# A change to a kernel

A Trainium2 kernel in raw Bass. Each change is traced through the code before it is run; then its result is given, and at the end why.

## The inputs

From the reference program:

~~~python
D_MODEL = 1024
BATCH = 1
SEQ = 256
DEPTH = 1
D_MIX = D_MODEL
D_MLSTM = D_MIX // 2
D_DIFF = D_MIX - D_MLSTM
ML_HEADS = 4
ML_HD = D_MLSTM // ML_HEADS
CONV_W = 4
CHUNK = 128
DA_HEADS = 4
DA_VD = D_DIFF // DA_HEADS
DA_QD = DA_VD // 2
Q_BLOCK = 128
REL_BUCKETS = 32
REL_MAX_DIST = 128
N_GROUPS = 4
EXP_PER_GROUP = 8
N_EXPERTS = N_GROUPS * EXP_PER_GROUP
TOP_K_FINE = 2
D_FF_EXP = 512
EPS = 1e-6
SUBLN_EPS = 1e-5
IN_COLS = 3 * D_MLSTM + 3 * D_DIFF
DEPTH_2 = 2
PLE_DIM = 256
D_FF = 2816
ROPE_THETA = 10000.0
RET_THETA = 10000.0
N_NORMS = 7
A_HEADS = 4
A_DK = 128
A_DV = 128
A_CHUNK = 64
B_Q_HEADS = 8
B_KV_HEADS = 2
B_HEAD_DIM = 64
B_WINDOW = 128
B_BLOCK = 128
C_HEADS = 4
C_DK = 256
C_DV = 512
C_CHUNK = 128
N_EVEN = (DEPTH_2 + 1) // 2
N_ODD = DEPTH_2 // 2
A_KW = A_HEADS * A_DK
A_VW = A_HEADS * A_DV
B_QW = B_Q_HEADS * B_HEAD_DIM
B_KW = B_KV_HEADS * B_HEAD_DIM
EVEN_IN = 2 * A_KW + 2 * A_VW + B_QW + 2 * B_KW
EVEN_OUT = A_VW + B_QW
C_KW = C_HEADS * C_DK
def setup_inputs(seed=0):
    out = dict(first_inputs(seed))
    for name, value in second_inputs(seed + 1).items():
        if name != "x":
            out[name + "_2"] = value
    return out
def setup_inputs(seed=0):
    import zlib
    import numpy as np
    out = dict(_drawn_inputs(seed))
    spreads = {}
    factors = {'b_rg': 3.401,
     'b_re': 3.521,
     'hgrn_lb_2': 6.872,
     'conv_b': 5.058,
     'm_norm_g': 3.312,
     'm_skip': 12.664,
     'da_norm_g': 2.976,
     'norm2_g': 2.815}
    for name, (base, spread) in spreads.items():
        noise = np.random.default_rng([zlib.crc32(name.encode()), seed]).standard_normal(out[name].shape)
        drawn = base * np.exp(spread * noise) if base else spread * noise
        out[name] = __import__('jax').numpy.asarray(drawn.astype(out[name].dtype))
    for name, factor in factors.items():
        out[name] = (out[name] * factor).astype(out[name].dtype)
    return out
~~~

## The kernel

This version passes the check below. Parts that the changes do not touch are left out, as marked.

~~~python
from contextlib import ExitStack
import numpy as np
import concourse.bass as bass
from concourse import mybir
ALU = mybir.AluOpType
ACT = mybir.ActivationFunctionType
F32 = mybir.dt.float32
F32R = mybir.dt.float32r
I32 = mybir.dt.int32
AX = mybir.AxisListType.X
P = 128
T = 256
NT = T // P
D = 1024
KC = D // P
UNIT = 2048
RING = 6
NH = 4
FF = 2816
FB = FF // 256
E = 32
CAP = 64
ROUNDS = T // CAP
BIG = 1.0e6
NEG = -1.0e30
EPS = 1e-6
SUBLN_EPS = 1e-5
LAM0 = 0.8 - 0.6
TWO_PI = 6.283185307179586
COLS = {}
def _table(entries):
    parts, at = [], 0
    for name, a in entries:
        a = np.asarray(a, np.float32)
        full = np.zeros((P, a.shape[1]), np.float32)
        full[:a.shape[0]] = a
        COLS[name] = (at, a.shape[1])
        at += a.shape[1]
        parts.append(full)
    return np.concatenate(parts, axis=1)
def _tables():
    i = np.arange(P)
    j = np.arange(2 * P)
    upto = (i[:, None] <= i[None, :]).astype(np.float32)
    always = _table([
        ("ident", np.eye(P)),
        ("mask3", np.concatenate([upto, np.ones((P, P)), upto], axis=1)),
# ... lines 48 to 53 stand in the diff
    large = 16 + (np.log(np.maximum(n, 1).astype(np.float32) / 16) / np.float32(np.log(8.0)) * 16).astype(np.int32)
    buckets = np.zeros((33, 384), np.float32)
    buckets[np.where(n < 16, n, np.minimum(large, 31)), m] = 1.0
    buckets[32, m] = m > T - 1
    first = _table([(f"sel{h}", (np.arange(NH)[:, None] == h) * np.ones((1, P))) for h in range(NH)]
                   + [("buckets", buckets), ("flip", np.eye(P)[::-1])])
    dist = i[:, None] + P - j[None, :]
    band = np.where((dist >= 0) & (dist < P), 0.0, NEG)
    rot = np.zeros((P, P), np.float32)
    for f in range(P):
        rot[f + 32 if f % 64 < 32 else f - 32, f] = -1.0 if f % 64 < 32 else 1.0
    dup = [(np.arange(P)[:, None] == 64 * g + i[None, :] % 64) for g in range(2)]
    second = _table([
        ("band3", np.concatenate([band[:, P:], band], axis=1)),
        ("rot", rot), ("dup0", dup[0]), ("dup1", dup[1]),
        ("duprot0", rot[:, i % 64]), ("duprot1", rot[:, 64 + i % 64]),
        ("freq_b", (10000.0 ** (-np.arange(0, 64, 2, dtype=np.float32) / np.float32(64)))[i % 32][:, None]),
        ("freq_c", (10000.0 ** (-np.linspace(0.0, 1.0, P, dtype=np.float32)))[:, None]),
    ])
    return always, first, second
def _decays():
    lg = np.log1p(-np.exp2(-5.0 - np.arange(NH, dtype=np.float32))).astype(np.float32)
    d = (np.arange(T)[None, :] - np.arange(P)[:, None]).astype(np.float32)
    out = np.where(d[None] >= 0, np.exp(np.maximum(d, 0.0)[None] * lg[:, None, None]), 0.0) / 16.0
# ... lines 78 to 84 stand in the diff
    scratch_dram = nc.dram_tensor("bias_rows", (NH, 384), F32, kind="Internal").ap()
    ctx = ExitStack()
    with ctx:
        def sb(name, shape, dt=F32):
            return ctx.enter_context(nc.sbuf_tensor(name, shape, dt))
        signals = {}
        def sig(name):
            if name not in signals:
                signals[name] = ctx.enter_context(nc.semaphore(name))
            return signals[name]
        ring_at = (nc.sbuf_base + 31) // 32 * 32
        raw = sb("raw", [P, RING, UNIT])
        wl = nc.alloc_sbuf_tensor_at("wl", [P, RING, UNIT], F32R, offset=ring_at)
        wh = sb("wh", [P, RING, UNIT], F32R)
        mring = nc.alloc_sbuf_tensor_at("mring", [P, 2 * RING + 4, UNIT], F32, offset=ring_at)
        aa = sb("aa", [P, 16, 2, T], F32R)
        ah, al = aa[:, :, 0, :], aa[:, :, 1, :]
        x = sb("x", [P, NT, D])
        arena_at = (nc.sbuf_base + 31) // 32 * 32
        arena = sb("arena", [P, 12288])
        scr = sb("scr", [P, 2048])
        cA = sb("cA", [P, ALWAYS.shape[1]])
        cB = sb("cB", [P, SECOND.shape[1]])
        gb = sb("gb", [P, D])
        vrow = gb[:, 0:256]
        vcol = sb("vcol", [P, 256])
        sm = sb("sm", [P, 176])
        nrounds_i = sb("nrounds_i", [1, 8], I32)
        acc = ctx.enter_context(nc.psum_tensor("acc", [P, 4, 512], F32))
        pw = ctx.enter_context(nc.psum_tensor("pw", [P, 4, 512], F32))
        def two(ap):
            return ap.rearrange("p (c t) -> p c t", c=2)
        def cst(name):
            c0, n = COLS[name]
            if name in ALWAYS_NAMES:
                return cA[:, c0:c0 + n]
            return cB[:, c0:c0 + n]
        ident = cst("ident")
        rd = ah[:, :, :].bitcast(F32)
        pF = arena[:, 0:5120]
        F_C, F_V, F_Z, F_Q, F_K = 0, 1024, 2048, 3072, 4096
        vd = arena[:, 5120:6144].rearrange("p (t n) -> p t n", t=NT)
        cact = arena[:, 6144:7168]
# ... lines 128 to 139 stand in the diff
        btile = gb[:, :].rearrange("p (h j) -> p h j", h=NH)
        gbias = sm[:, 0:2]
        lamq = sm[:, 2:6]
        relb = sm[:, 6:10]
        brow = arena[:, 11368:11752]
        gu = arena[:, 0:512]
        hid = arena[:, 512:1024].rearrange("p (e c s) -> p e c s", e=2, c=4)
        sel = arena[:, 1536:1792].rearrange("p (t e s) -> p t e s", t=NT, e=2)
        gate_now = arena[:, 1792:1796].rearrange("p (t e) -> p t e", t=NT)
        selT = nc.alloc_sbuf_tensor_at("selT", [P, T], F32R, offset=arena_at + 4 * 2048)
        y_hi = nc.alloc_sbuf_tensor_at("y_hi", [P, D], F32R, offset=arena_at + 4 * 6144)
        y_lo = nc.alloc_sbuf_tensor_at("y_lo", [P, D], F32R, offset=arena_at + 4 * 7168)
        slot_gate = sm[:, 56:57]
        gate_all = arena[:, 2560:2820].rearrange("p (t e) -> p t e", t=NT)
        pos_all = arena[:, 2820:3080].rearrange("p (t e) -> p t e", t=NT)
        wr = arena[:, 3080:3368].rearrange("p (c g) -> p c g", g=36)
        br = arena[:, 3368:3404]
        rt = arena[:, 3404:4096]
        h2 = arena[:, 4096:6144].rearrange("p (t k f) -> p t k f", t=NT, k=KC)
        h2T = arena[:, 6144:8192].rearrange("p (c t) -> p c t", c=KC)
        masks = rt[:, 264:328].rearrange("p (t e) -> p t e", t=NT)
        gate_tok, hid_rows = (scr[:, k:k + 512].rearrange("p (t n) -> p t n", t=NT) for k in (0, 1024))
        silu_s = arena[:, 8192:8448].rearrange("p (c s) -> p c s", c=4)
        held = (arena[:, 10240:12288], scr[:, :])
        xg = arena[:, 8704:9728].rearrange("p (k s) -> p k s", k=KC)
        zr = ctx.enter_context(nc.sbuf_tensor("zr", [P, P], F32R))
        sinks = sm[:, 160:168]
# ... lines 167 to 199 left out
        M_SLOT = [4, 5, 10, 11, 0, 6, 1, 7, 2, 8, 3, 9]
# ... lines 201 to 217 left out
            def more(self, name, n=1):
                self.seen[name] = self.seen.get(name, 0) + n
                self.eng.wait_ge(sig(name), self.seen[name])
# ... lines 221 to 236 left out
        def _(sp):
            w = Waits(sp)
            def load(ep, u, src, it=0, shape="p k n -> p (k n)"):
# ... lines 240 to 242 left out
                slot = u % RING
                k = src.shape[1]
                dst = raw[:, slot, :].rearrange("p (k n) -> p k n", k=k)
                sp.dma_start(dst[:, :, 0:src.shape[2]], src).then_inc(sig(f"{ep}_landed{slot}"), 16)
# ... lines 247 to 253 left out
            def expert_unit(n, x, dst_slot=None, landed="m_landed"):
                if n < 8:
                    wt = (a["w_eg"], a["w_eu"])[n % 2]
                    k0 = 4 * (n % 4 // 2)
                    src = wt[0, bass.ds(x, 1)].rearrange("o (p k) n -> p (o k) n", k=KC)[:, k0:k0 + 4, :]
                else:
                    k0 = 2 * ((n - 8) // 2)
                    src = a["w_ed"][0, bass.ds(x, 1)].rearrange("o (p k) n -> p (o k) n", k=4)[:, k0:k0 + 2, :]
                slot = M_SLOT[n] if dst_slot is None else dst_slot
                space = held[n] if dst_slot == "held" else mring[:, slot, :]
                dst = space.rearrange("p (k n) -> p k n", k=src.shape[1])
                sp.dma_start(dst, src).then_inc(sig(f"{landed}{n}"), 16)
# ... lines 266 to 341 left out
                        load("b", u + 2, w2v[:, bass.ds(it * 2 + par, 1)].rearrange("p o k n -> p (o k) n"), it)
                load("b", u0 + 32, rows_unit(w2, 20))
            for l in range(2):
                ffn(l, 1)
                if l == 0:
                    w1, w2 = a["even_w_in_2"][0], a["even_w_out_2"][0]
                else:
                    w1, w2 = a["odd_w_in_2"][0], a["odd_w_out_2"][0]
                for j in range(UB[(l, "mix_out")] - UB[(l, "mix_in")]):
                    load("b", UB[(l, "mix_in")] + j, cols_unit(w1, (ODD_ORDER if l else EVEN_ORDER)[j] * 256))
                for j in range(UB[(l, "ffn2")] - UB[(l, "mix_out")]):
                    load("b", UB[(l, "mix_out")] + j, rows_unit(w2, 2 * j if l else (2 * j + 4) % 8))
                ffn(l, 2)
                load("b", UB[(l, "ple_proj")], rows_unit(a["ple_w_proj_2"][l], 0))
                for j in range(4):
                    load("b", UB[(l, "ple_gate")] + j, rows_unit(a["ple_w_gate_2"][l], 2 * j))
            for t in range(NT):
                for half in range(2):
                    sp.wait_ge(sig("out_ready"), 2 * t + half + 1)
                    part = slice(half * 512, (half + 1) * 512)
                    sp.dma_start(out_v[:, t, part], x[:, t, part]).then_inc(sig("out_stored"), 16)
            sp.wait_ge(sig("out_stored"), 64)
        @block.gpsimd
        def _(pool):
            w = Waits(pool)
            def small(dst, src, name):
                pool.dma_start(dst, src, allow_slow_non_contiguous=True).then_inc(sig(name), 16)
# ... lines 369 to 374 stand in the diff
            small(vrow[112:120, 0:128], a["norm1_g"].rearrange("l (c p) -> (l c) p", p=P), "gain_rows")
            small(vrow[V_CW:V_CW + 16, 128:256], a["conv_w"].rearrange("l j (c p) -> (l j c) p", p=P), "rows")
            small(vrow[V_CB:V_CB + 4, 128:256], a["conv_b"].rearrange("l (c p) -> (l c) p", p=P), "rows")
            small(vrow[V_MG:V_MG + 4, 128:256], a["m_norm_g"].rearrange("l (c p) -> (l c) p", p=P), "rows")
            small(vrow[V_SK:V_SK + 4, 128:256], a["m_skip"].rearrange("l (c p) -> (l c) p", p=P), "rows")
            small(vrow[V_DA:V_DA + 1, 128:256], a["da_norm_g"], "rows")
            small(vrow[V_LB:V_LB + 8, 128:256], a["hgrn_lb_2"].rearrange("l (c p) -> (l c) p", p=P), "rows")
            small(vrow[V_HG:V_HG + 1, 128:256], a["hgrn_onorm_g_2"], "rows")
            small(vrow[V_RG:V_RG + 4, 128:256], a["ret_onorm_g_2"].rearrange("l (c p) -> (l c) p", p=P), "rows")
            pool.wait_ge(sig("a_landed1"), 16)
# ... lines 385 to 391 stand in the diff
            small(relb[0:32, :], a["rel_bias"], "relb")
            w.more("bias_rows")
            pool.dma_start(scratch_dram, brow[0:NH, :]).then_inc(sig("bias_stored"), 16)
            pool.wait_ge(sig("bias_stored"), 16)
            small(btile, bass.AP(scratch_dram.tensor, 0, [[1, P], [384, NH], [1, T]]), "btile")
            w.more("btile_used")
            gain(a["norm2_g"], 0)
            small(wr[:, :, 0:4], a["w_rg"][0].rearrange("(p c) g -> p c g", c=KC), "router")
            small(wr[:, :, 4:36], a["w_re"][0].rearrange("(p c) g j -> p c (g j)", c=KC), "router")
            small(br[:, 0:4], bass.AP(a["b_rg"].tensor, 0, [[0, P], [1, 4]]), "router")
            small(br[:, 4:36], bass.AP(a["b_re"].tensor, 0, [[0, P], [1, 32]]), "router")
            w.more("gain_free")
            gain(a["normf_g"], 0)
            small(cB[:, :], a["consts_second"], "consts")
            for l in range(2):
                w.more("gain_free")
                gain(a["norm_g_2"], (l * 7 + 1) * D)
                if l == 0:
                    pos_dst = arena[:, 7168:7424].bitcast(I32)
                else:
                    pos_dst = scr[:, 512:768].bitcast(I32)
                w.more("pos_space")
                small(pos_dst, bass.AP(a["positions_2"].tensor, 0, [[0, P], [1, T]]), "pos")
                if l == 0:
                    small(sinks, bass.AP(a["attn_sinks_2"].tensor, 0, [[0, P], [1, 8]]), "pos")
                else:
                    small(cB[:, 0:DECAYS.shape[1]], a["decays"], "pos")
# ... lines 419 to 428 left out
                small(arena[:, 2048:2560].rearrange("p (t n) -> p t n", t=NT),
# ... lines 430 to 433 left out
        def _(pe):
            w = Waits(pe)
            def mm(out, lhs, rhs, start=True, stop=True):
                return pe.matmul(out, lhs, rhs, start=start, stop=stop, skip_group_check=True)
# ... lines 438 to 530 left out
            for t in range(NT):
                w.more("xn_ready")
                for c in range(KC):
                    last = pe.transpose(turned_at(c, t * P, (t + 1) * P), xn[:, t, c * P:(c + 1) * P], ident)
                    if t == 0 and c == KC - 1:
                        w.more("gain_rows", 32)
                        pe.transpose(acc[:, 2, 0:P], vrow[:, 0:P], ident).then_inc(sig("gains_turned"), 1)
# ... lines 538 to 566 left out
            def turn_heads(src, dst):
                w.more("heads_normed")
                for h in range(NH):
                    for t in range(NT):
                        last = pe.transpose(dst[:, h // 2, (h % 2) * T + t * P:(h % 2) * T + (t + 1) * P],
                                            src[:, t, h, :], ident)
# ... lines 573 to 585 left out
            def diff_out(h):
                w.more("weights_ready")
                turned = acc[:, 0, :] if h < 3 else pw[:, 2, :]
                for t in range(3):
                    last = pe.transpose(turned[:, t * P:(t + 1) * P], dmix[:, t * P:(t + 1) * P], ident)
# ... lines 591 to 600 left out
                    q = pF[64 * c:64 * c + 64, F_Q + h * T:F_Q + (h + 1) * T]
                    k = pF[64 * c:64 * c + 64, F_K + h * T:F_K + (h + 1) * T]
                    mm(b[:, 0:P], q[:, 0:P], k[:, 0:P])
                    last = mm(b[:, P:P + T], q[:, P:T], k)
                last.then_inc(sig("pairs_ready"), 1)
            keep_clock(20, acc[:, 3, :])
            project(0)
            project(1)
            w.more("rows", 128)
            pe.transpose(acc[:, 0, 0:P], vrow[:, P:2 * P], ident).then_inc(sig("rows_turned"), 1)
            project(2)
            w.more("consts_first", 16)
            w.more("relb", 16)
            w.more("relb_neg")
            mm(acc[0:NH, 3, 0:384], relb[0:33, :], cst("buckets")[0:33, :]).then_inc(sig("psum_for_dve"), 1)
            project(3)
            w.more("mweights", 80)
            w.more("cact")
            w.more("bias_rows")
            for j in range(2):
                for h in range(NH):
                    last = mm(acc[:, 2 * j + h // 2, (h % 2) * T:(h % 2 + 1) * T], mqk[:, (j * NH + h) * P:(j * NH + h + 1) * P],
                              cact[:, h * T:(h + 1) * T])
            last.then_inc(sig("qk_psum"), 1)
            project(4)
            w.more("qm")
            w.more("km")
# ... lines 628 to 634 stand in the diff
            for t in range(NT):
                for h in range(NH):
                    last = pe.transpose(acc[:, 2 + t, h * P:(h + 1) * P],
# ... lines 638 to 644 stand in the diff
                last = mm(pw[:, 2 + half, :], cst("flip"), gb[:, half * 512:(half + 1) * 512])
            last.then_inc(sig("psum_for_act"), 1)
            project(6)
            w.more("gate_rows")
            for t in range(NT):
                pe.transpose(acc[:, 1, t * 4:t * 4 + 4], a_row[:, t * P:(t + 1) * P], ident[0:NH, 0:NH])
                pe.transpose(acc[:, 1, 8 + t * 4:12 + t * 4], nm_row[:, t * P:(t + 1) * P], ident[0:NH, 0:NH])
            w.more("vt1", 2)
            for h in range(NH):
                last = mm(acc[:, 2 + h // 2, (h % 2) * T:(h % 2 + 1) * T], cst(f"sel{h}")[0:NH, :], mx_row)
            last.then_inc(sig("psum_for_dve"), 1)
            evacuated(6)
            w.more("bias_ready")
            diff_logits(0)
            project(7)
            w.more("exponents_ready", 4)
            mlstm_scores(0)
            mlstm_scores(1)
            w.more("pairs_used")
            mlstm_scores(2)
            mlstm_scores(3)
            evacuated(7)
            diff_out(0)
            for h in range(NH):
                mlstm_values(h)
            project(8)
# ... lines 671 to 695 left out
            def turn_h2(t, half):
                w.more("h2_ready")
                for c in range(4 * half, 4 * half + 4):
                    last = pe.transpose(pw[:, 2 * t + half, (c % 4) * P:(c % 4 + 1) * P], h2[:, t, c, :], ident)
# ... lines 700 to 714 left out
            routed(1, 1).then_inc(sig("psum_for_dve"), 1)
            keep_clock(22, pw[:, 3, :])
            w.more("masks")
            ones = cst("mask3")[:, P:2 * P]
            mm(acc[:, 1, 0:32], cst("before"), masks[:, 0, :])
            mm(acc[:, 1, 32:64], cst("before"), masks[:, 1, :], True, False)
            mm(acc[:, 1, 32:64], ones, masks[:, 0, :], False, True)
            mm(acc[:, 1, 64:96], ones, masks[:, 0, :], True, False)
            mm(acc[:, 1, 64:96], ones, masks[:, 1, :], False, True).then_inc(sig("psum_for_dve"), 1)
# ... lines 724 to 754 left out
            def turn_gated(e):
                for c in range(4):
                    last = pe.transpose(pw[:, GU_BANK[e], c * P:(c + 1) * P], gu[:, c:512:4], ident)
                last.then_inc(sig("gu_turned"), 1)
            def down(twos, odd):
                for j in range(2):
                    for e in range(2):
                        down_landed(8 + 2 * j + e, twos, odd)
                    for cc in range(2):
                        c = 2 * j + cc
                        for half in range(2):
                            for e in range(2):
                                n = 8 + 2 * j + e
                                slot = M_SLOT[n] if odd else 2 * RING + n - 8
                                wt = mring[:, slot, cc * D + half * 512:cc * D + (half + 1) * 512]
# ... lines 770 to 779 left out
            def slots_turned(i):
                pe.wait_ge(sig("gate_now"), i + 1)
                pe.wait_ge(sig("sel_ready"), i + 1)
                for t in range(NT):
                    pe.transpose(pw[:, 3, t * P:(t + 1) * P], sel[:, t, :, :].rearrange("p e s -> p (e s)"), ident)
# ... lines 785 to 864 left out
            def ffn(l, n, idx):
# ... lines 866 to 876 left out
                def step(it, b, last=False):
# ... lines 878 to 882 left out
                    if by_tile:
                        w.more("dve_for_pe", 2)
                        for c in range(2):
                            for t in range(NT):
                                turned = pe.transpose(acc[:, 0, c * T + t * P:c * T + (t + 1) * P], hid_rows[:, t, c * P:(c + 1) * P], ident)
# ... lines 888 to 904 left out
                if n == 2:
                    w.more("p_loaded", 16)
                    pe.wait_ge(sig("ff_gate"), activations(idx, FB - 1))
                    for c in range(2):
                        for t in range(NT):
                            last = pe.transpose(pw[:, 0, c * T + t * P:c * T + (t + 1) * P], pt[:, t, c * P:(c + 1) * P], ident)
                    last.then_inc(sig("psum_for_act"), 1)
                last_rows("b", ((u0 + 31, 10), (u0 + 32, 8)), lambda i: pe.wait_ge(sig("ff_ready"), activations(idx, FB - 2 + i)))
            def ple(l):
# ... lines 914 to 923 left out
                def turn_plain(t):
                    for c in range(KC):
                        last = pe.transpose(plain_turned(t, c), x[:, t, c * P:(c + 1) * P], ident)
# ... lines 927 to 949 left out
            def even():
# ... lines 951 to 959 left out
                def rotated():
                    evacuated(3)
                    for c in range(4):
                        mm(acc[:, c // 2, (c % 2) * T:(c % 2 + 1) * T], cst("rot"), qb[:, c * T:(c + 1) * T])
                    for g in range(2):
                        mm(acc[:, 2, g * T:(g + 1) * T], cst(f"dup{g}"), kb)
                        last = mm(acc[:, 3, g * T:(g + 1) * T], cst(f"duprot{g}"), kb)
                    last.then_inc(sig("psum_for_dve"), 1)
# ... lines 968 to 978 left out
                def values(s):
                    for h in (2 * s, 2 * s + 1):
                        w.more("weights_ready")
                        for j in range(3):
                            last = pe.transpose(acc[:, h % 2, j * P:(j + 1) * P], swl[h % 2][:, j * P:(j + 1) * P], ident)
# ... lines 984 to 1053 left out
            def odd():
# ... lines 1055 to 1080 left out
                def turn_head(h):
# ... lines 1082 to 1084 left out
                    for cc in range(4):
                        for t in range(NT):
                            last = pe.transpose(pw[:, 2 + cc // 2, (cc % 2) * T + t * P:(cc % 2) * T + (t + 1) * P],
                                                oo[:, t * 4 + h, cc * P:(cc + 1) * P], ident)
# ... lines 1089 to 1148 left out
        def _(act):
# ... lines 1150 to 1160 left out
            def silu_table():
                act.activation(sm[:, 170:171], cst("tie")[:, 0:1], ACT.Silu)
            def sqrt_table():
                act.activation(sm[:, 171:172], cst("tie")[:, 0:1], ACT.Sqrt)
# ... lines 1165 to 1178 left out
            def evac_in(p):
                u = FIRST_ORDER[p]
                used("a", p)
                src = pw[:, p % 2, :]
                if u in (4, 5):
                    act.activation(pF[:, u * 512:(u + 1) * 512], src, ACT.Tanh, scale=0.5).then_inc(sig("proj_evac"), 1)
                elif u < 10:
                    act.activation(pF[:, u * 512:(u + 1) * 512], src, ACT.Copy).then_inc(sig("proj_evac"), 1)
                else:
                    act.activation(vd[:, :, (u - 10) * 256:(u - 9) * 256], src.rearrange("p (t n) -> p t n", t=NT),
                                   ACT.Copy).then_inc(sig("proj_evac"), 1)
            def num_copy(h):
                w.more("heads_ready")
                bank = (acc[:, 2, :], acc[:, 3, :], pw[:, 2, :], pw[:, 3, :])[h]
                src = bank[:, 0:258].rearrange("p (t d) -> p t d", t=NT)
                act.activation(sm[:, 32:40].rearrange("p (t h) -> p t h", t=NT)[:, :, h:h + 1], src[:, :, P:P + 1],
                               ACT.Copy).then_inc(sig("den_copied"), 1)
                w.more("den_copied")
                act.activation(ob[:, :, h, :], src[:, :, 0:P], ACT.Copy).then_inc(sig("heads_copied"), 1)
# ... lines 1198 to 1204 left out
                    act.activation(lo[:, c, P:P + T], lo[:, c, P:P + T], ACT.Exp, bias=sm[:, k + 2:k + 3],
                                   accum_out=sm[:, k + 10:k + 11]).then_inc(sig("exponentials"), 1)
            def diff_copies(h):
                w.more("weights_turned_psum")
                turned = acc[:, 0, :] if h < 3 else pw[:, 2, :]
                act.activation(dmixT, turned[:, 0:384], ACT.Copy).then_inc(sig("weights_turned"), 1)
                w.more("heads_ready")
                b = acc[:, 1, (h % 2) * T:(h % 2 + 1) * T] if h < 3 else pw[:, 3, 0:T]
                act.activation(ob2[:, :, h, :], b.rearrange("p (t d) -> p t d", t=NT), ACT.Copy).then_inc(sig("heads_copied"), 1)
            def gated_highs(heads):
                for h in heads:
                    w.more("head_gated")
                    act.activation(ah[:, 8 + h, :], arena[:, F_C + h * T:F_C + (h + 1) * T], ACT.Copy, scale=0.5).then_inc(sig("high"), 1)
            w.passed("first_tile")
            for p in range(1, 7):
                split("a", p)
                if p == 6:
                    w.more("qk_psum")
                    act.activation(qm.rearrange("p (b n) -> p b n", b=2), acc[:, 0:2, :], ACT.Copy).then_inc(sig("qm"), 1)
                if p >= 2:
                    evac_in(p - 2)
                if p == 3:
                    w.more("rows_turned")
                    act.activation(vcol[:, P:2 * P], acc[:, 0, 0:P], ACT.Copy).then_inc(sig("vcol"), 1)
                if p == 4:
                    w.more("dve_result")
# ... lines 1231 to 1237 stand in the diff
            act.activation(vt1[:, :, :, 0:P], acc[:, 2:4, :].rearrange("p t (h d) -> p t h d", h=NH), ACT.Copy).then_inc(sig("vt1"), 1)
            w.more("dve_result")
            act.activation(scr[0:NH, 1024:1280], scr[0:NH, 1280:1536], ACT.Exp, scale=-1.0).then_inc(sig("gate_exp"), 1)
            w.more("gate_exp")
            act.activation(scr[0:NH, 1280:1536], scr[0:NH, 1024:1280], ACT.Ln, bias=1.0).then_inc(sig("act_result"), 1)
            evac_in(5)
            w.more("psum_for_act")
            act.activation(gb[:, :].rearrange("p (b n) -> p b n", b=2), pw[:, 2:4, :], ACT.Copy).then_inc(sig("bias_ready"), 1)
            split("a", 8)
            evac_in(6)
            w.more("gate_cols")
            act.activation(sm[:, 24:32], sm[:, 24:32], ACT.Exp).then_inc(sig("floor"), 1)
            for h in range(NH):
                w.more("exponents_ready")
                act.activation(mw[h], mw[h], ACT.Exp, scale=-1.0).then_inc(sig("exponentials"), 1)
            diff_exps(0)
            split("a", 9)
            evac_in(7)
            diff_copies(0)
            for h in range(NH):
                num_copy(h)
            split("a", 10)
            evac_in(8)
            w.more("sum_ready")
            for g in range(2 * NH):
                act.activation(square_out[:, g, :], ob[:, g // NH, g % NH, :], ACT.Square, bias=sm[:, 40 + g:41 + g],
# ... lines 1264 to 1440 left out
            def gated_rms(u, col=None):
                for t in range(NT):
                    act.activation(sm[:, 158:159], cst("tie")[:, 0:1], ACT.Sigmoid)
# ... lines 1444 to 1489 left out
            def even():
# ... lines 1491 to 1494 left out
                def evac(p):
# ... lines 1496 to 1501 left out
                    src = pw[:, p % 2 if p > 1 else 2, :]
                    tt = src.rearrange("p (t n) -> p t n", t=NT)
                    if j in (4, 5):
                        ins = act.activation(ia[:, :, (j - 4) * 256:(j - 3) * 256], tt, ACT.Copy)
                    elif j == 10:
                        act.activation(kb, src[:, 0:T], ACT.Copy).then_inc(sig("kb"), 1)
                        w.more("kb")
                        ins = act.activation(vb, src[:, T:2 * T].rearrange("p (t n) -> p t n", t=NT), ACT.Copy)
                    else:
                        c0 = j * 512 if j < 4 else (j - 2) * 512
                        func = {0: ACT.Copy, 1: ACT.Sigmoid, 3: ACT.Silu, 4: ACT.Copy}[j // 2]
                        ins = act.activation(arena[:, c0:c0 + 512], src, func)
# ... lines 1514 to 1638 left out
        def _(dve):
# ... lines 1640 to 1672 left out
            dve.tensor_tensor_reduce(scr[:, D:2 * D], x[:, 0, :], x[:, 0, :], 1.0 / D, EPS,
                                     ALU.mult, ALU.add, sm[:, 10:11]).then_inc(sig("meansq_ready"), 1)
# ... lines 1675 to 1687 left out
            def bias_rows():
                w.more("psum_for_dve")
                dve.tensor_copy(brow[0:NH, :], acc[0:NH, 3, 0:384]).then_inc(sig("bias_rows"), 1)
            def convolution():
                w.more("proj_evac", 2)
                w.more("vcol")
                for s in range(4):
                    for c in range(4):
                        src, dst = pF[:, F_C + c * T:F_C + (c + 1) * T], cact[:, c * T:(c + 1) * T]
                        tap = small_col(V_CW + (3 - s) * 4 + c)
                        if s == 0:
                            ins = dve.tensor_scalar(dst, src, tap, small_col(V_CB + c), ALU.mult, ALU.add)
                        else:
                            ins = dve.scalar_tensor_tensor(dst[:, s:T], src[:, 0:T - s], tap, dst[:, s:T], ALU.mult, ALU.add)
                        ins.then_inc(sig("dve_step"), 1)
                    w.more("dve_step", 4)
                dve.sem_inc(sig("dve_result"), 1)
            def lam():
                then(dve.tensor_tensor(sm[:, 92:93], sm[:, 90:91], sm[:, 91:92], ALU.subtract))
                then(dve.tensor_scalar(sm[:, 92:93], sm[:, 92:93], LAM0, None, ALU.add))
                then(dve.tensor_scalar(sm[:, 93:94], small_col(V_DA), 1.0 - LAM0, None, ALU.mult))
                dve.sem_inc(sig("lam"), 1)
            def gate_rows():
                w.more("psum_for_dve")
                f, g_abs, g_ln, g_i = (scr[0:NH, k:k + T] for k in (768, 1280, 1280, 1536))
                ones_row = scr[0:NH, 1792:2048]
                dve.memset(ones_row, 1.0).then_inc(sig("dve_step"), 1)
                then(dve.tensor_scalar(f, acc[0:NH, 0, T:2 * T], gbias[0:NH, 1:2], None, ALU.add), n=2)
                then(dve.tensor_scalar(g_abs, f, -1.0, None, ALU.mult))
                dve.tensor_tensor(g_abs, f, g_abs, ALU.max).then_inc(sig("dve_result"), 1)
                dve.tensor_scalar(g_i, acc[0:NH, 0, 0:T], gbias[0:NH, 0:1], None, ALU.add).then_inc(sig("dve_step"), 1)
                then(dve.tensor_scalar(f, f, 0.0, None, ALU.min), n=2)
                w.more("act_result", 2)
                then(dve.tensor_tensor(f, f, g_ln, ALU.subtract))
                fsum = scr[0:NH, 1024:1280]
                then(dve.tensor_tensor_scan(fsum, ones_row, f, 0.0, ALU.mult, ALU.add))
                then(dve.tensor_tensor(a_row, g_i, fsum, ALU.subtract))
                then(dve.tensor_tensor_scan(mx_row, ones_row, a_row, 0.0, ALU.mult, ALU.max))
                then(dve.tensor_tensor(nm_row, fsum, mx_row, ALU.add))
                then(dve.tensor_scalar(nm_row, nm_row, -1.0, None, ALU.mult))
                dve.sem_inc(sig("gate_rows"), 1)
            for p in range(1, 4):
                split("a", p)
            convolution()
            w.more("mweights", 80)
            dve.tensor_tensor(sm[0:64, 88:90], lamq[0:64, 0:4:2], lamq[0:64, 1:4:2], ALU.mult).then_inc(sig("lam_prod"), 1)
            bias_rows()
            for p in range(4, 7):
                split("a", p)
            w.more("qk_psum")
            dve.tensor_copy(km.rearrange("p (b n) -> p b n", b=2), acc[:, 2:4, :]).then_inc(sig("km"), 1)
            dve.memset(vt1[:, :, :, P:P + 1], 1.0).then_inc(sig("vt1"), 1)
            split("a", 7)
            gate_rows()
            split("a", 8)
            lam()
            w.more("psum_for_dve")
            dve.tensor_copy(sm[:, 16:32], acc[:, 1, 0:16]).then_inc(sig("gate_cols"), 1)
            w.more("gate_cols")
            dve.wait_ge(sig("bias_stored"), 16)
# ... lines 1748 to 1750 left out
                dve.tensor_scalar(e[:, 0:T], mrow, sm[:, 16 + h:17 + h], 0.0, ALU.subtract, ALU.max).then_inc(sig("dve_step"), 1)
                then(dve.tensor_scalar(e[:, T:T + P], mrow[:, P:T], sm[:, 20 + h:21 + h], 0.0, ALU.subtract, ALU.max), n=2)
                dve.sem_inc(sig("exponents_ready"), 1)
            def diff_max(h):
# ... lines 1755 to 1758 left out
                for t, (c0, n) in enumerate(((0, P), (P, T))):
                    bias = btile[:, h, T - n:T].unsqueeze(1).broadcast_to([P, 2, n])
                    dve.scalar_tensor_tensor(lo[:, :, c0:c0 + n], b[:, :, c0:c0 + n], 64 ** -0.5, bias, ALU.mult, ALU.add).then_inc(sig("dve_step"), 1)
# ... lines 1762 to 1772 left out
                    dve.tensor_scalar(lo[:, 1, c0:c0 + n], lo[:, 1, c0:c0 + n], sm[:, 113 + 2 * t:114 + 2 * t], None, ALU.mult).then_inc(sig("dve_step"), 1)
# ... lines 1774 to 1782 left out
            for h in range(NH):
                w.more("exponentials")
                then(dve.tensor_tensor(mw[h], mw[h], cst("mask3"), ALU.mult))
# ... lines 1786 to 1792 left out
            for h in range(NH):
                dve.tensor_scalar(arena[:, F_C + h * T:F_C + (h + 1) * T], cact[:, h * T:(h + 1) * T], small_col(V_SK + h), None,
# ... lines 1795 to 1815 left out
            dve.tensor_scalar(sm[:, 64:72], sm[:, 64:72], 1.0 / P, EPS, ALU.mult, ALU.add).then_inc(sig("dve_result"), 1)
# ... lines 1817 to 1820 left out
            then(dve.tensor_tensor(obf, obf, bc(means), ALU.add))
# ... lines 1822 to 1826 left out
            def head_rstd(src, eps):
                sq = scr[:, 0:1024].rearrange("p (g d) -> p g d", g=8)
                then(dve.tensor_tensor(sq, src, src, ALU.mult))
                then(dve.reduce_sum(sm[:, 64:72], sq, AX))
                dve.tensor_scalar(sm[:, 64:72], sm[:, 64:72], 1.0 / P, eps, ALU.mult, ALU.add).then_inc(sig("dve_result"), 1)
                w.more("act_result")
                then(dve.reciprocal(sm[:, 80:88], sm[:, 72:80]))
                dve.tensor_tensor(src, src, bc(sm[:, 80:88]), ALU.mult).then_inc(sig("heads_normed"), 1)
            def y_of(h):
                return arena[:, F_C + h * T:F_C + (h + 1) * T]
            def gated(heads):
                for h in heads:
                    dve.scalar_tensor_tensor(y_of(h), pF[:, F_Z + h * T:F_Z + (h + 1) * T], 1.0, y_of(h), ALU.add,
# ... lines 1840 to 1846 left out
            for h in range(NH):
                src = acc[:, 2 + h // 2, (h % 2) * T:(h % 2 + 1) * T]
                dve.scalar_tensor_tensor(y_of(h), src, small_col(V_MG + h), y_of(h), ALU.mult, ALU.add).then_inc(sig("dve_step"), 1)
# ... lines 1850 to 1878 left out
            def sum_halves(t):
                w.more("squares", 2)
                dve.tensor_tensor(sm[:, 10 + t:11 + t], sm[:, 152 + 2 * t:153 + 2 * t], sm[:, 153 + 2 * t:154 + 2 * t],
                                  ALU.add).then_inc(sig("sum_ready"), 1)
# ... lines 1883 to 1886 left out
            for t in range(NT):
# ... lines 1888 to 1891 left out
                for h, xh in halves(t):
                    dve.tensor_tensor(xh, xh, acc[:, 2 * t + h, :], ALU.add).then_inc(sig("x_new"), 1)
# ... lines 1894 to 1903 left out
            w.more("psum_for_dve")
            w.more("router", 64)
            lr = rt[:, 0:72].rearrange("p (t n) -> p t n", t=NT)
            for t in range(NT):
                dve.tensor_tensor(lr[:, t, :], acc[:, 0, t * 36:(t + 1) * 36], br, ALU.add).then_inc(sig("dve_step"), 1)
# ... lines 1909 to 1913 left out
            def first_max(src, n, top, hot, tie):
                then(dve.tensor_reduce(top, src, AX, ALU.max))
                then(dve.tensor_tensor(hot, src, wide(top, n), ALU.is_equal))
                then(dve.tensor_tensor(hot, hot, tie.unsqueeze(1).broadcast_to([P, NT, n]), ALU.mult))
                then(dve.tensor_reduce(rt[:, 84:86], hot, AX, ALU.max))
                then(dve.tensor_tensor(hot, hot, wide(rt[:, 84:86], n), ALU.is_equal))
            tie4, tie8 = cst("tie")[:, 0:4], cst("tie")[:, 4:12]
# ... lines 1921 to 1935 left out
            then(dve.scalar_tensor_tensor(rest, hot1, NEG, sel8, ALU.mult, ALU.add))
# ... lines 1937 to 1946 left out
            then(dve.tensor_tensor(both, hot1, hot2, ALU.add))
# ... lines 1948 to 1952 left out
            then(dve.tensor_scalar(rt[:, 230:232], rt[:, 82:84], 1.0, None, ALU.add))
# ... lines 1954 to 1956 left out
            w.more("psum_for_dve")
            for t in range(NT):
                dve.scalar_tensor_tensor(pos_all[:, t, 0:32], masks[:, t, :], -BIG, acc[:, 1, t * 32:(t + 1) * 32], ALU.mult, ALU.add).then_inc(sig("dve_step"), 1)
            then(dve.tensor_reduce(rt[:, 256:257], acc[:, 1, 64:96], AX, ALU.max), n=3)
            dve.sem_inc(sig("positions_read"), 1)
            slots = cst("slot")[:, 0:CAP].unsqueeze(1).unsqueeze(1).broadcast_to([P, NT, 2, CAP])
# ... lines 1963 to 1968 left out
            then(dve.tensor_tensor(hot1, hot1, hot2, ALU.add))
            in_group(hot1, gate_all)
            for r in range(1, ROUNDS):
                dve.tensor_scalar(pos_all[:, :, r * 32:(r + 1) * 32], pos_all[:, :, 0:32], -float(r * CAP), None, ALU.add).then_inc(sig("dve_step"), 1)
                dve.tensor_copy(gate_all[:, :, r * 32:(r + 1) * 32], gate_all[:, :, 0:32]).then_inc(sig("dve_step"), 1)
                dve.tensor_scalar(rt[:, 256 + r:257 + r], rt[:, 256:257], r * CAP + 0.5, None, ALU.is_gt).then_inc(sig("dve_step"), 1)
# ... lines 1975 to 2004 left out
            def diagonal(t):
                sum_halves(t)
                rstd(t)
                dve.tensor_scalar(diag[:, t, :], ident, sm[:, 14 + t:15 + t], None, ALU.mult).then_inc(sig("diag_ready"), 1)
            for t in range(NT):
                dve.wait_ge(sig("scattered"), t + 1)
                for h, xh in halves(t):
                    dve.tensor_tensor(xh, xh, acc[:, 2 * t + h, :], ALU.add).then_inc(sig("x_new"), 1)
# ... lines 2013 to 2028 left out
            def normed_half(t, h):
                dve.scalar_tensor_tensor(x[:, t, h * 512:(h + 1) * 512], scr[:, t * D + h * 512:t * D + (h + 1) * 512],
                                         sm[:, 14 + t:15 + t], x[:, t, h * 512:(h + 1) * 512],
                                         ALU.mult, ALU.add).then_inc(sig("x_new"), 1)
            def add_normed(u, normed=True, col=None, spare=0):
                w.more("gain_loaded", 16)
                for t in range(NT):
# ... lines 2036 to 2042 left out
                    dve.tensor_tensor(scr[:, t * D:t * D + 512], acc[:, 2 * t, :], gb[:, 0:512], ALU.mult).then_inc(sig("dve_step"), 1)
# ... lines 2044 to 2050 left out
                    dve.tensor_tensor(sm[:, 10 + t:11 + t], sm[:, 152 + 2 * t:153 + 2 * t], sm[:, 153 + 2 * t:154 + 2 * t],
                                      ALU.add).then_inc(sig("sum_ready"), 1)
# ... lines 2053 to 2064 left out
                    if normed:
                        sum_halves(t)
                        rstd(t)
                        dve.tensor_scalar(diag[:, t, :], ident, sm[:, 14 + t:15 + t], None, ALU.mult).then_inc(sig("diag_ready"), 1)
# ... lines 2069 to 2084 left out
                        dve.tensor_tensor(scr[:, t * D + h * 512:t * D + (h + 1) * 512], sg[:, t, part], gb[:, part], ALU.mult).then_inc(sig("dve_step"), 1)
# ... lines 2086 to 2161 left out
            def trig_angles(l, freq):
# ... lines 2163 to 2168 left out
                then(dve.tensor_scalar(k, ang, 1.0 / TWO_PI, magic, ALU.mult, ALU.add))
                then(dve.tensor_scalar(k, k, magic, None, ALU.subtract))
                c1 = 6.28125
                c2 = float(np.round((TWO_PI - c1) * 2 ** 20) / 2 ** 20)
                for c in (c1, c2, TWO_PI - c1 - c2):
                    then(dve.scalar_tensor_tensor(ang, k, -c, ang, ALU.mult, ALU.add))
                then(dve.tensor_scalar(ang, ang, 3.1415925, -3.1415925, ALU.min, ALU.max))
                dve.sem_inc(sig("dve_result"), 1)
            def trig_cosines(l):
# ... lines 2178 to 2180 left out
                then(dve.tensor_scalar(cos, cos, -2.0, 1.0, ALU.mult, ALU.add))
            def even():
# ... lines 2183 to 2188 left out
                trig_angles(0, cst("freq_b"))
# ... lines 2190 to 2192 left out
                then(dve.tensor_scalar(sm[:, 128:132], sm[:, 124:128], -1.0, 1.0, ALU.mult, ALU.add))
                b16 = bsum.rearrange("p (g c) -> p g c", c=64)
                kd16 = kd.rearrange("p (g c) -> p g c", c=64)
                def log_sums():
                    w.more("act_result")
                    dve.tensor_scalar(fk, fk, -1.0, 1.0, ALU.mult, ALU.add).then_inc(sig("dve_step"), 1)
                    for g in range(16):
                        dve.tensor_tensor_scan(bsum[:, g * 64:(g + 1) * 64], cst("mask3")[:, P:P + 64], kd[:, g * 64:(g + 1) * 64],
                                               0.0, ALU.mult, ALU.add).then_inc(sig("dve_step"), 1)
# ... lines 2202 to 2207 left out
                    dve.tensor_tensor(qs, qs, eb, ALU.mult).then_inc(sig("dve_step"), 1)
                    dve.tensor_tensor(ks, ks, fk, ALU.mult).then_inc(sig("dve_step"), 1)
                    dve.tensor_tensor(kd, kd, fk, ALU.mult).then_inc(sig("dve_step"), 1)
# ... lines 2211 to 2216 left out
                    dve.tensor_tensor(far[2], kd4[:, :, 1, :], by(2), ALU.mult).then_inc(sig("dve_step"), 1)
                    dve.tensor_tensor(far[0], kd4[:, :, 0, :], by(1), ALU.mult).then_inc(sig("dve_step"), 1)
# ... lines 2219 to 2226 left out
                def roped():
                    w.more("psum_for_dve")
                    q_psum = acc[:, 0:2, :].rearrange("p b (c t) -> p (b c) t", c=2)
                    tmp = scr[:, 0:1024]
                    dve.tensor_tensor(v4(tmp, 4), q_psum, over(sin, 4), ALU.mult).then_inc(sig("dve_step"), 1)
                    dve.tensor_tensor(v4(qr, 4), v4(qb, 4), over(cos, 4), ALU.mult).then_inc(sig("dve_step"), 1)
                    dve.tensor_tensor(v4(kr, 2), v4(acc[:, 2, :], 2), over(cos, 2), ALU.mult).then_inc(sig("dve_step"), 1)
                    dve.tensor_tensor(v4(scr[:, 1024:1536], 2), v4(acc[:, 3, :], 2), over(sin, 2), ALU.mult).then_inc(sig("dve_step"), 1)
                    w.more("dve_step", 4)
                    dve.tensor_tensor(qr, qr, tmp, ALU.add).then_inc(sig("dve_step"), 1)
                    dve.tensor_tensor(kr, kr, scr[:, 1024:1536], ALU.add).then_inc(sig("dve_step"), 1)
                    w.more("dve_step", 2)
                    dve.sem_inc(sig("roped"), 1)
                def forget():
                    w.more("proj_evac", 5)
                    for h in range(NH):
                        f = fk[:, h * T:(h + 1) * T]
                        dve.tensor_scalar(f, f, sm[:, 128 + h:129 + h], sm[:, 124 + h:125 + h], ALU.mult, ALU.add).then_inc(sig("dve_step"), 1)
                    w.more("dve_step", 4)
                    dve.sem_inc(sig("dve_result"), 1)
                def soft(s):
                    for h in (2 * s, 2 * s + 1):
# ... lines 2249 to 2253 left out
                        then(dve.scalar_tensor_tensor(lo, pw[:, 2 + h % 2, 0:384], 64 ** -0.5, cst("band3"), ALU.mult, ALU.add))
# ... lines 2255 to 2259 left out
                def weighed(s):
                    for h in (2 * s, 2 * s + 1):
                        k = 96 + 8 * (h % 2)
                        w.more("exponentials", 3)
                        then(dve.tensor_tensor(sm[:, k + 2:k + 4], sm[:, k + 2:k + 4], sm[:, k + 4:k + 6], ALU.add))
# ... lines 2265 to 2267 left out
                            dve.tensor_scalar(e, e, sm[:, k + 6 + t:k + 7 + t], None, ALU.mult).then_inc(sig("dve_step"), 1)
# ... lines 2269 to 2292 left out
                def masked(h):
# ... lines 2294 to 2296 left out
                    then(dve.tensor_tensor(swl[h % 2], pw[:, 2 + h % 2, 0:384], cst("mask3"), ALU.mult))
# ... lines 2298 to 2323 left out
            def odd():
# ... lines 2325 to 2327 left out
                def turn(c):
                    x1, x2 = (arena[:, (2 * c + k) * T:(2 * c + k + 1) * T] for k in range(2))
                    t1, t2 = scr[:, 512:768], scr[:, 768:1024]
                    dve.tensor_tensor(t1, x2, sin, ALU.mult).then_inc(sig("dve_step"), 1)
                    dve.tensor_tensor(t2, x1, sin, ALU.mult).then_inc(sig("dve_step"), 1)
                    w.more("dve_step", 2)
                    dve.tensor_tensor(x1, x1, cos, ALU.mult).then_inc(sig("dve_step"), 1)
                    dve.tensor_tensor(x2, x2, cos, ALU.mult).then_inc(sig("dve_step"), 1)
                    w.more("dve_step", 2)
                    dve.tensor_tensor(x1, x1, t1, ALU.subtract).then_inc(sig("dve_step"), 1)
                    dve.tensor_tensor(x2, x2, t2, ALU.add).then_inc(sig("dve_step"), 1)
# ... lines 2339 to 2345 left out
                    dve.tensor_tensor(wt[:, 0:T], acc[:, h % 2, 0:T], dec, ALU.mult).then_inc(sig("dve_step"), 1)
                    dve.tensor_tensor(wt[:, T:T + P], acc[:, h % 2, T:T + P], dec[:, 0:P], ALU.mult).then_inc(sig("dve_step"), 1)
# ... lines 2348 to 2366 left out
                for j in range(3, 24):
# ... lines 2368 to 2370 left out
                    if j == 6:
                        trig_angles(1, cst("freq_c"))
# ... lines 2373 to 2398 left out
INPUTS = ["x", "w_in", "conv_w", "conv_b", "w_mq", "w_mk", "w_mgate", "b_mgate", "m_norm_g", "m_skip", "lambda_qk",
# ... lines 2400 to 2403 left out
def kernel(**inputs):
# ... lines 2405 to 2410 left out
    for name, value in given.items():
        v = np.ascontiguousarray(value)
# ... lines 2413 to 2417 left out
~~~

## The check

Each version is built for the chip and then run in the instruction-level simulator with its race detector on. The run must end, and the outputs must be finite and agree with the reference within bounds. A version can fail by a data race, a semaphore race, a deadlock, NaN or inf, wrong values, a read of memory that it has not written, or a refusal by the build. The simulator fills memory that was never written with NaN and refuses most reads of bytes that still belong to an earlier tile. The race detector takes semaphore waits and drains, with what follows from them, as order. Queue order serves between TensorE's matmuls and transposes, except in the row-tile case below; on another engine it does not order a compute instruction's write after an earlier compute instruction's read, whatever the distance. It also counts as data races, when nothing orders them, two engines on one PSUM bank and 32-partition quadrant, reads included; two matmuls from different row tiles of one tiling mode into one bank and quadrant; and two Pool instructions in which different Q7 cores both read or both write the same 16 partitions, the cores being counted from each operand's start partition. A wait on an engine's compute instruction covers its earlier compute instructions. Most reads of SBUF or PSUM bytes last written under another tensor's name are refused, padding included.

## Change 1, to the kernel above

~~~diff
--- before.py
+++ after.py
@@ -48,6 +48,7 @@
         ("before", (i[:, None] < i[None, :])),
         ("slot", np.tile(np.arange(CAP) - BIG, 2)[None, :] * np.ones((P, 1))),
         ("tie", np.concatenate([4 - np.arange(4), 8 - np.arange(8)])[None, :] * np.ones((P, 1))),
+        ("gate_sum", (i[:, None] % 32 == np.arange(8)[None, :])),
     ])
     m = np.arange(2 * T - 1 - P)
     n = np.maximum(T - 1 - m, 0)
@@ -78,7 +79,7 @@
     return np.ascontiguousarray(out.transpose(1, 0, 2).reshape(P, NH * T).astype(np.float32))
 ALWAYS, FIRST, SECOND = _tables()
 DECAYS = _decays()
-ALWAYS_NAMES = ("ident", "mask3", "before", "slot", "tie")
+ALWAYS_NAMES = ("ident", "mask3", "before", "slot", "tie", "gate_sum")
 def two_block_kernel(nc, a, out):
     x_in = a["x"].rearrange("b (t p) d -> p (b t) d", p=P)
     out_v = out.rearrange("b (t p) d -> p (b t) d", p=P)
@@ -128,12 +129,12 @@
         mqk = arena[:, 7168:8192]
         qm, km = arena[:, 8192:9216], arena[:, 9216:10240]
         vt1 = arena[:, 10240:11272].rearrange("p (t h d) -> p t h d", t=NT, h=NH)
-        wg = arena[:, 11272:11368].rearrange("p (c g) -> p c g", g=8)
+        wg = sb("wg", [P, 12, 32])
         a_row, nm_row, mx_row = (scr[0:NH, k * T:(k + 1) * T] for k in range(3))
         mw = [arena[:, k:k + 384] for k in (7168, 7552, 11368, 11752)]
         ob = arena[:, F_V:F_V + 1024].rearrange("p (t h d) -> p t h d", t=NT, h=NH)
         ob2 = arena[:, 9216:10240].rearrange("p (t h d) -> p t h d", t=NT, h=NH)
-        both_gates = arena[0:2 * NH, F_C:F_C + T]
+        gate_parts = arena[:, F_C:F_C + T]
         square_out = arena[:, 7168:8192].rearrange("p (g d) -> p g d", g=8)
         dlog = [a_.rearrange("p (c j) -> p c j", c=2) for a_ in (scr[:, 0:768], arena[:, 8192:8960])]
         dmix, dmixT = scr[:, 768:1152], scr[:, 1152:1536]
@@ -369,6 +370,7 @@
             def gain(vec, offset):
                 small(gb[:, :], bass.AP(vec.tensor, offset, [[0, P], [1, D]]), "gain_loaded")
             pool.memset(vrow, 0.0).then_inc(sig("rows_zero"), 1)
+            pool.memset(wg[:, :, :], 0.0).then_inc(sig("wg_zero"), 1)
             w.more("rows_zero")
             small(cA[:, :], a["consts_always"], "consts")
             small(vrow[0:112, 0:128], a["norm_g_2"].rearrange("l n (c p) -> (l n c) p", p=P), "gain_rows")
@@ -385,7 +387,8 @@
             small(cB[:, 0:FIRST.shape[1]], a["consts_first"], "consts_first")
             small(mqk[:, 0:512].rearrange("p (h n) -> p h n", h=NH), a["w_mq"][0].rearrange("h p n -> p h n"), "mweights")
             small(mqk[:, 512:1024].rearrange("p (h n) -> p h n", h=NH), a["w_mk"][0].rearrange("h p n -> p h n"), "mweights")
-            small(wg, a["w_mgate"][0].rearrange("(c p) g -> p c g", p=P), "mweights")
+            w.more("wg_zero")
+            small(wg[:, :, 0:2 * NH], a["w_mgate"][0].rearrange("(c p) g -> p c g", p=P), "mweights")
             small(gbias[0:NH, :], bass.AP(a["b_mgate"].tensor, 0, [[1, NH], [NH, 2]]), "mweights")
             small(lamq[0:64, :], bass.AP(a["lambda_qk"].tensor, 0, [[1, 64], [64, 4]]), "mweights")
             pool.memset(relb[32:33, :], NEG).then_inc(sig("relb_neg"), 1)
@@ -628,7 +631,7 @@
             evacuated(4)
             for c in range(12):
                 src = (qm, km, pF[:, F_V:F_V + 1024])[c // 4][:, (c % 4) * T:(c % 4 + 1) * T]
-                last = mm(acc[0:2 * NH, 0, 0:T], wg[:, c, :], src, c == 0, c == 11)
+                last = mm(acc[32 * (c % 4):32 * (c % 4 + 1), 0, 0:T], wg[:, c, :], src, c < 4, c >= 8)
             last.then_inc(sig("psum_for_act"), 1)
             w.more("lam_prod")
             mm(acc[:, 1, 16:18], cst("mask3")[0:64, P:2 * P], sm[0:64, 88:90]).then_inc(sig("psum_for_act"), 1)
@@ -638,7 +641,8 @@
                                         pF[:, F_V + h * T + t * P:F_V + h * T + (t + 1) * P], ident)
             last.then_inc(sig("psum_for_act"), 1)
             w.more("gates_copied")
-            mm(acc[0:NH, 0, T:2 * T], ident[0:2 * NH, NH:2 * NH], both_gates).then_inc(sig("psum_for_dve"), 1)
+            mm(acc[0:NH, 0, T:2 * T], cst("gate_sum")[:, NH:2 * NH], gate_parts)
+            mm(acc[0:NH, 1, T:2 * T], cst("gate_sum")[:, 0:NH], gate_parts).then_inc(sig("psum_for_dve"), 1)
             project(5)
             w.more("btile", 16)
             for half in range(2):
@@ -1231,7 +1235,7 @@
                     act.activation(cact, cact, ACT.Silu).then_inc(sig("cact"), 1)
             split("a", 7)
             w.more("psum_for_act")
-            act.activation(both_gates, acc[0:2 * NH, 0, 0:T], ACT.Copy).then_inc(sig("gates_copied"), 1)
+            act.activation(gate_parts, acc[:, 0, 0:T], ACT.Copy).then_inc(sig("gates_copied"), 1)
             w.more("psum_for_act")
             act.activation(sm[:, 90:92], acc[:, 1, 16:18], ACT.Exp).then_inc(sig("act_result"), 1)
             w.more("psum_for_act")
@@ -1715,7 +1719,7 @@
                 then(dve.tensor_scalar(f, acc[0:NH, 0, T:2 * T], gbias[0:NH, 1:2], None, ALU.add), n=2)
                 then(dve.tensor_scalar(g_abs, f, -1.0, None, ALU.mult))
                 dve.tensor_tensor(g_abs, f, g_abs, ALU.max).then_inc(sig("dve_result"), 1)
-                dve.tensor_scalar(g_i, acc[0:NH, 0, 0:T], gbias[0:NH, 0:1], None, ALU.add).then_inc(sig("dve_step"), 1)
+                dve.tensor_scalar(g_i, acc[0:NH, 1, T:2 * T], gbias[0:NH, 0:1], None, ALU.add).then_inc(sig("dve_step"), 1)
                 then(dve.tensor_scalar(f, f, 0.0, None, ALU.min), n=2)
                 w.more("act_result", 2)
                 then(dve.tensor_tensor(f, f, g_ln, ALU.subtract))
~~~

### Trace

1. The hunks, in order.
- Table: `cA` gains `gate_sum`, [128, 8], 1 where `p % 32 == g`; the name joins `ALWAYS_NAMES`.
- `wg` leaves `arena[:, 11272:11368]` and becomes its own tensor `sb("wg", [P, 12, 32])`.
- `both_gates` (8 partitions) becomes `gate_parts` (128 partitions), same columns `F_C:F_C + T`.
- Pool: new `memset(wg)` with `wg_zero`; the `w_mgate` DMA waits on it and fills `wg[:, :, 0:8]`.
- PE: the twelve gate matmuls go to four quadrants of `acc` bank 0 with flags `c < 4`, `c >= 8`.
- PE: the selector matmul becomes two, into `acc[0:4, 0, 256:512]` and `acc[0:4, 1, 256:512]`.
- ACT: the copy reads all 128 partitions of `acc[:, 0, 0:T]`.
- DVE: `g_i` reads bank 1 instead of bank 0.

2. SBUF space. `wg` adds 1536 bytes per partition, `cA` 32. Can the total be formed? `raw` 49152, `wh` 49152, `aa` 32768, `x` 8192, `arena` 49152, `scr` 8192, `gb` 4096, `vcol` 1024, `sm` 704, `nrounds_i` 32, `zr` 512: 202976. Old `cA`: 128+384+128+128+12 = 780 columns, new 788, 3152 bytes. `cB`: 384+128×5+2 = 1026 columns, 4104 bytes. With `wg`: 202976+3152+4104+1536 = 211768. The Trainium skill, SBUF — State Buffer, gives about 208 KiB usable, 212992 bytes. Rounding to 32 adds 16 for `cA` and 24 for `cB`: 211808. The margin is about 1,200 bytes. Lines 167 to 199 are left out and may allocate more; the printed lines fit.

3. `wg` initialisation. `pool.memset(wg...)` increments `wg_zero`; `w.more("wg_zero")` waits for 1 before the DMA, so the write after write is ordered. PE's `w.more("mweights", 80)` covers the DMA, and through it the memset. The number of `mweights` DMAs stays five: mq, mk, wg, gbias, lamq, 80. All 32 columns are written under the name `wg`.

4. Pool neighbours. `memset(vrow)` and `memset(wg)` are issued back to back with no wait between them. The check counts two Pool instructions in which different Q7 cores write the same 16 partitions, counted from each operand's start partition. Both start at partition 0 and span 128, so core k writes partitions 16k to 16k+15 in each: the same core. The later `pool.memset(relb[32:33, :], NEG)` starts at partition 32, so core 0 writes partition 32, which core 2 wrote in `memset(wg)`. Is that ordered? `w.more("wg_zero")` stands before it in Pool's stream. That wait closes it.

5. Gate matmuls by hand. c=0: partitions 0:32, `qm` head 0, start. c=3: 96:128, start. c=4: 0:32, `km` head 0, accumulate. c=7: 96:128, accumulate. c=11: 96:128, v head 3, stop. The Trainium skill, PSUM — Partial Sum Buffer, states that a first matmul clears the bits of the bank only on the quadrants it writes and that groups in different quadrants are independent. So the start at c=1 leaves quadrant 0's bits set, and c=4 adds. K is 128 for all, so there is one row tile; column positions 0, 32, 64, 96 match the output start partitions. Quadrant h row g holds the three terms of head h for gate g; rows 8 to 31 hold zeros from the zero columns. All of `acc[:, 0, 0:256]` is written before ACT reads it, after `psum_for_act` on the last matmul.

6. Wider write into bank 0. The old write touched quadrant 0; the new one touches all four. The earlier reader is ACT's `qm` copy of `acc[:, 0:2, :]`, and PE has `w.more("qm")` first. DVE's `km` copy reads banks 2 and 3. No other engine holds bank 0 then.

7. Wider write `gate_parts` = `arena[:, 0:256]`, the convolution input of head 0. DVE's `convolution` reads it and waits out its `dve_step` before `dve_result`; ACT waited `dve_result` at `p == 4`, ahead of this copy. That wait orders all partitions.

8. Sum. `gate_sum[:, 4:8]` picks rows 4..7, 36..39, 68..71, 100..103: the forget gates summed over heads. `[:, 0:4]` gives the input gates. Shapes: lhsT [128, 4], rhs [128, 256], out [4, 256], inside one bank. `cA` is loaded under `consts`; PE used `ident` from it earlier. Zero rows times zero weights stay finite. Values agree up to summation order.

9. New PE write into bank 1, quadrant 0. ACT's stream is:
`act.activation(gate_parts, ...).then_inc(sig("gates_copied"), 1)`,
`w.more("psum_for_act")`,
`act.activation(sm[:, 90:92], acc[:, 1, 16:18], ACT.Exp).then_inc(sig("act_result"), 1)`.
The Exp reads bank 1 on all 128 partitions, quadrant 0 included. PE's stream: the `lam_prod` matmul into `acc[:, 1, 16:18]`, the transposes into banks 2 and 3, `w.more("gates_copied")`, then the two sum matmuls. Is the bank-1 matmul ordered with the Exp? `gates_copied` comes from the instruction before the Exp, so it covers the copy and earlier ACT work only. The Exp waits the `psum_for_act` increment of the `lam_prod` matmul, which precedes the new matmul on PE. Neither waits for the other; the lines between are all printed in the diff. Columns differ (16:18 against 256:512), but the check counts two engines on one bank and quadrant. In the old code this matmul wrote bank 0 only, whose ACT reader was the copy that `gates_copied` covers. This is an unordered PE write against an ACT read on every schedule.

10. New DVE read of bank 1. `gate_rows` waits `psum_for_dve`, now from the bank-1 matmul. The `g_i` instruction is issued straight after `g_abs` max increments `dve_result`; `w.more("act_result", 2)` comes later. The wait chain gives DVE PE's knowledge: `gates_copied`, not the Exp. DVE's `split("a", 7)` body is left out; ACT's own `split("a", 7)` precedes the Exp. So the DVE read and the ACT Exp read of bank 1 quadrant 0 are also unordered on the printed lines, reads included.

11. Later writers of bank 1. The transposes into `acc[:, 1, t*4:...]` follow `w.more("gate_rows")`, incremented after the `then` chain that follows `g_i`. Ordered. Semaphore counts are unchanged: one `psum_for_dve` increment for the pair, and matmuls complete in program order per the Trainium skill, TensorE: Matmul & The Clock Gate.

12. Weighing. Space fits by about 1.1 KiB on the printed allocations; a refusal by the build stays possible from unseen lines or the output at partition 96, but nothing printed shows one. Accumulation flags and values trace correct. The bank-1 conflict of step 9 has no ordering on any schedule and is met before that of step 10. The forecast is a data race on `acc` bank 1, quadrant 0, between the second `gate_sum` matmul and ACT's Exp of `acc[:, 1, 16:18]`.

Verdict before the run: it fails with a data race (chance of passing: 8 in 100).

### Result

The version failed with a data race.

~~~text
PsumBankConflict: PSUM bank conflict (core 0): PE WRITE(acc) and the earlier Activation READ(acc) both use PSUM bank 1, partitions 0-31, and nothing orders them: the earlier instruction is Activation instruction #31 and engine PE is only synchronized with Activation instructions through #30.
Prior Instruction I-8073 : ACT Activation wait:S[psum_for_act]>=2 out=[dt.float32@sm_set+90:[[176, 128], [1, 2]]] in=[dt.float32@acc_set+528:[[2048, 128], [1, 2]], 0, 1, 0] func=ActivationFunctionType.Exp  update:S[act_result]++1
Current Instruction I-1553 :  PE Matmult out=[dt.float32@acc_set+768:[[2048, 4], [1, 256]]] in=[dt.float32@arena_set:[[12288, 128], [1, 256]], dt.float32@cA_set+780:[[788, 128], [1, 4]]] start_tensor_calc=True stop_tensor_calc=True tile_size=(128, 32) tile_position=(0, 0)  update:S[psum_for_dve]++1
~~~

## Trying a fix

Step 9 found this fault: the PE write at `acc_set+768` is the second `gate_sum` matmul, and Activation instruction #31 is the Exp at `acc_set+528`; PE knows only #30. Returning this sum to bank 0, columns 0:T, also removes step 10's DVE read.

~~~diff
--- before.py
+++ after.py
@@ -643,5 +643,5 @@
             w.more("gates_copied")
             mm(acc[0:NH, 0, T:2 * T], cst("gate_sum")[:, NH:2 * NH], gate_parts)
-            mm(acc[0:NH, 1, T:2 * T], cst("gate_sum")[:, 0:NH], gate_parts).then_inc(sig("psum_for_dve"), 1)
+            mm(acc[0:NH, 0, 0:T], cst("gate_sum")[:, 0:NH], gate_parts).then_inc(sig("psum_for_dve"), 1)
             project(5)
             w.more("btile", 16)
@@ -1720,5 +1720,5 @@
                 then(dve.tensor_scalar(g_abs, f, -1.0, None, ALU.mult))
                 dve.tensor_tensor(g_abs, f, g_abs, ALU.max).then_inc(sig("dve_result"), 1)
-                dve.tensor_scalar(g_i, acc[0:NH, 1, T:2 * T], gbias[0:NH, 0:1], None, ALU.add).then_inc(sig("dve_step"), 1)
+                dve.tensor_scalar(g_i, acc[0:NH, 0, 0:T], gbias[0:NH, 0:1], None, ALU.add).then_inc(sig("dve_step"), 1)
                 then(dve.tensor_scalar(f, f, 0.0, None, ALU.min), n=2)
                 w.more("act_result", 2)
~~~

Both sums now write bank 0, whose ACT reader is the copy that `gates_copied` covers. The partial sums there have already been copied, so overwriting them is safe. The second start clears only written bits, leaving the forget sums in columns T:2T intact. DVE reads bank 0 after `psum_for_dve`, and no semaphore count changes. The remaining risk is a later fault on left-out lines; a pass is likely. Chance of passing: 90 in 100.

The patched version passed the check.

The run confirms that no race on `acc` remains on the paths it executed and that the outputs agree with the reference; the patched version was not run on a chip. The patch cures the fault without a new wait and keeps the four-quadrant sums. It gives up the separate bank for the input gates. The `g_i` hunk was not tested alone. A PE wait for the Exp's `act_result` would be another place to mend, but its count rests on left-out lines.

## Why change 1 failed

Two engines must not use one PSUM bank and quadrant at once, even on disjoint columns; the check states this, and so does the PSUM page that step 5 names. Before the change the selector matmul stayed out of the Exp's bank.

That page says an overlap on a chip raises `PSUM_COLLISION` and can give the reader wrong data, less of it for a small read; the Exp can start right after the copy, and the matmul after the first `gate_sum` matmul that follows it (not run on a chip).

The trace in hindsight. Step 9 decided it and named the pair that the message reports. Its remark that the lines between are all printed in the diff is loose: the first lines of PE's transpose loop into banks 2 and 3 stand in the kernel listing, and they hold no wait. The sums of step 2 recount, and the message confirms 788 columns for `cA`. The failing version built and ran, which settles the doubts of steps 2 and 12 about space and the output at partition 96 for the build only. The patched version keeps the loop of step 5 and agrees with the reference in the simulator. Step 10's conflict was not reported, since the run stopped earlier, and the patch removes its read of bank 1. Step 2 rested on left-out lines, step 8 on an unprinted `consts` wait, and step 10 on the unprinted `split` body.

To carry over. When a matmul output moves to another PSUM bank, list every ACT and DVE access to that bank and quadrant near it, whatever the columns. Check that each is ordered with the matmul: a wait of PE before the matmul covers that access or a later compute instruction on the same engine, directly or through another engine, or the access itself comes after a wait for the matmul. A wait on the instruction just before the access does not cover it.
